# A change to a kernel

A Trainium2 kernel in raw Bass. Each change is traced through the code before it is run; then its result is given, and at the end why.

## The inputs

From the reference program:

~~~python
D_MODEL = 1024
BATCH = 1
SEQ = 256
DEPTH = 2
N_MIXERS = 4
GRID_W = 64
CONV_K = 5
NORM_EPS = 1e-6
GDN_HEADS = 8
GDN_DK = 128
GDN_DV = 128
GDN_CHUNK = 64
GDN_QK = GDN_HEADS * GDN_DK
GDN_V = GDN_HEADS * GDN_DV
GDN_CONV_CH = 2 * GDN_QK + GDN_V
GDN_IN = GDN_CONV_CH + GDN_V + 4 * GDN_HEADS
SSD_INNER = 2 * D_MODEL
SSD_HEADDIM = 64
SSD_HEADS = SSD_INNER // SSD_HEADDIM
SSD_GROUPS = 4
SSD_STATE = 128
SSD_CHUNK = 64
SSD_BC = SSD_GROUPS * SSD_STATE
SSD_CONV_CH = SSD_INNER + 2 * SSD_BC
SSD_IN = SSD_INNER + SSD_CONV_CH + 2 * SSD_HEADS
SWA_HEADS = 16
SWA_KV_HEADS = 4
SWA_HEADDIM = 64
SWA_WINDOW = 128
SWA_IN = (SWA_HEADS + 2 * SWA_KV_HEADS) * SWA_HEADDIM
SWA_OUT = SWA_HEADS * SWA_HEADDIM
ROPE_THETA = 10000.0
NA_HEADS = 16
NA_HEADDIM = 64
NA_ROWS = 8
NA_COLS = 16
NA_WIDTH = NA_HEADS * NA_HEADDIM
NA_IN = 3 * NA_WIDTH
PEER_HEADS = 8
PEER_NKEYS = 128
PEER_EXPERTS = PEER_NKEYS * PEER_NKEYS
PEER_QDIM = 256
PEER_HALF = PEER_QDIM // 2
PEER_TOPK = 16
~~~

The reference program's inputs, by name, type and shape:

~~~text
x: float32 [1, 256, 1024]
norm_mix: float32 [2, 1024]
norm_ffn: float32 [2, 1024]
norm_final: float32 [1024]
gdn_w_in: float32 [1, 1024, 4128]
gdn_conv: float32 [1, 5, 3072]
gdn_a_log: float32 [1, 2, 8]
gdn_dt_bias: float32 [1, 2, 8]
gdn_norm: float32 [1, 128]
gdn_w_out: float32 [1, 1024, 1024]
ssd_w_in: float32 [1, 1024, 5184]
ssd_conv: float32 [1, 5, 3072]
ssd_conv_b: float32 [1, 3072]
ssd_a_log: float32 [1, 2, 32]
ssd_dt_bias: float32 [1, 2, 32]
ssd_d: float32 [1, 32]
ssd_norm: float32 [1, 2048]
ssd_w_out: float32 [1, 2048, 1024]
swa_w_in: float32 [0, 1024, 1536]
swa_sink: float32 [0, 16]
swa_w_out: float32 [0, 1024, 1024]
na_w_in: float32 [0, 1024, 3072]
na_rpb: float32 [0, 16, 15, 31]
na_w_out: float32 [0, 1024, 1024]
peer_w_q: float32 [2, 1024, 2048]
peer_keys: float32 [2, 8, 2, 128, 128]
peer_u: float32 [2, 16384, 1024]
peer_v: float32 [2, 16384, 1024]
~~~

## The kernel

This version passes the check below. Parts that the changes do not touch are left out, as marked.

~~~python
from contextlib import ExitStack
import numpy as np
import concourse.bass as bass
from concourse import mybir
F32 = mybir.dt.float32
F32R = mybir.dt.float32r
U32 = mybir.dt.uint32
ALU = mybir.AluOpType
ACT = mybir.ActivationFunctionType
AX = mybir.AxisListType
P = 128
D = 1024
KD = D // P
T = 256
NT = T // P
EPS = 1e-6
TAPS = 5
GH = 8
GC = 3 * GH
GSYS = 2 * GH * NT
GB = GSYS // 4
LEVELS = 7
SH = 32
SP_ = 64
SG = 4
SR = SH // SG
SI = SH * SP_
SX = SI // P
SC = SX + 2 * SG
PH = 8
HP = 2 * PH
TOPK = 16
NEG = -3.0e38
RING = 4
SPLIT = 4
EARLY = 48
def host_constants():
    j, i = np.arange(P)[:, None], np.arange(P)[None, :]
    rows = [j == i, j <= i, j >= i, j < i, j > i, np.ones((P, P)), np.broadcast_to(i, (P, P))]
    levels = []
    for flip in (False, True):
        for level in range(LEVELS):
            b = 1 << level
            hi, lo = (j, i) if flip else (i, j)
            levels.append((hi // b % 2 == 1) & (lo // b == hi // b - 1))
    return [np.stack([np.asarray(r, np.float32) for r in m], axis=1) for m in (rows, levels)]
C_EYE, C_UPI, C_LOI, C_UPS, C_LOS, C_ONE, C_IOTA, C_ALL = range(8)
def weight_stream(a):
    order = []
    for hf in range(2):
        order += [(("gz", hf, k), a["gdn_z"][hf, k]) for k in range(KD // 2)]
    order += [(("gq", m), a["gdn_qkv"][m]) for m in range(GC)]
    order += [(("go", k), a["gdn_out"][k]) for k in range(GH)]
    tables = []
    def peer(lyr):
        run = [(("pq", lyr, m), a["peer_wq"][lyr, m]) for m in range(HP)]
        tables.append(len(order) + len(run))
        return run + [None] * (2 * P)
    order += peer(0)
    order += [(("sx", m), a["ssd_xbc"][m]) for m in range(SC)]
    for nb in range(SG):
        order += [(("sz", nb, k), a["ssd_z"][nb, k]) for k in range(KD // 2)]
    order += [(("so", k), a["ssd_out"][k]) for k in range(SX)]
    order += peer(1)
    return order, {o[0]: n for n, o in enumerate(order) if o is not None}, tables
def hybrid_encoder(nc, a, out):
    order, at, tables = weight_stream(a)
    ctx = ExitStack()
    with ctx:
# ... lines 70 to 90 left out
        def flat(v, names):
            return v.rearrange(f"p {names} -> p ({names})")
# ... lines 93 to 96 left out
        p_ag = [sb("p_ag_" + s, [P, 2, T], F32R) for s in ("hi", "lo")]
        const = sb("const", [P, C_ALL, P])
        arena = sb("arena", [P, P * T])
# ... lines 100 to 131 left out
        g_pad = flat(g_Y, "s d")[:, 0:4 * 260].rearrange("p (s w) -> p s w", s=4)
        g_acc = flat(g_Y, "s d")[:, 1040:1040 + 4 * T].rearrange("p (s w) -> p s w", s=4)
        g_E = g_feat[:, 2 * GH:3 * GH, :]
# ... lines 135 to 149 left out
        s_dt, s_da, s_ac, s_nac = (tiny(NT, 2 * SH) for _ in range(4))
        over_g = cutter(g_scratch, 512)
        s_z, s_mx, s_ab = (over_g(NT, 2 * SH) for _ in range(3))
        s_ss, s_ms, s_root, s_inv, s_new, s_rstd = (tiny(NT, SG) for _ in range(6))
# ... lines 154 to 157 left out
        s_y = take(NT, SI)
        s_skip = take(NT, SI)
        s_CB = take(SG, NT, 3, P)
        s_pad = take(4, 260)
        s_acc = take(4, T)
        s_E = take(2, NT, 3, P)
# ... lines 164 to 167 left out
        take(EARLY * T)
        p_qT = take(HP, T)
        p_s = take(NT, HP, P)
        p_cand = take(NT * PH, TOPK * TOPK)
        p_kT = flat(p_cand, "h k")[:, 0:HP * P].rearrange("p (h k) -> p h k", h=HP)
        p_hot = flat(p_qT, "h t").rearrange("p (h k) -> p h k", h=NT * PH)
        p_top = take(NT, HP, TOPK)
        p_idx = take(NT, HP, TOPK, dt=U32)
        p_idxf = take(NT, HP, TOPK)
        p_best = take(NT * PH, TOPK)
        p_pos = take(NT * PH, TOPK, dt=U32)
        p_ab = take(2, NT * PH, TOPK, dt=U32)
        p_abf = take(2, NT * PH, TOPK)
        p_key = take(2, NT * PH, TOPK)
        p_gate = take(NT * PH, TOPK)
        p_sum, p_rsum = take(NT * PH), take(NT * PH)
        p_map = arena[:, :].rearrange("p (i t) -> p i t", i=P)
        take = cutter(work, 2304)
        p_T = take(3, T)
        p_A = take(8, P)
        p_B = [flat(v[:, :, :], "s t").rearrange("p (s d) -> p s d", s=4) for v in p_ag]
        p_minus = g_scratch[:, 0:T]
        p_sq = take(4, P)
        p_act = work[:, 0:2 * T].rearrange("p (s t) -> p s t", s=2)
        row = [flat(p[0:SH, :, :], "s t") for p in p_ag]
        pick = sb("pick", [SH, SH], F32R)[:, :]
        x_loaded, small_loaded, gain_loaded = sem("x_loaded"), sem("small_loaded"), sem("gain_loaded")
        const_loaded = sem("const_loaded")
        last_gain_loaded = sem("last_gain_loaded")
        landed = [sem(f"unit_landed{i}") for i in range(RING)]
        hi_ready, lo_ready = sem("hi_ready"), sem("lo_ready")
        half_used = sem("half_used")
        dve_chain = sem("dve_chain")
        n_sq, n_mean, n_rooted, n_h, n_hTps, n_hT = (sem("n_" + s) for s in (
            "squares", "mean", "root", "h", "hT_psum", "hT"))
        row_hi, row_lo, picks, n_hTlo, oT_lo, keys_loaded, s_wg_loaded = sem("row_hi"), sem("row_lo"), sem("picks"), sem("n_hT_lo"), sem("oT_lo"), sem("keys_loaded"), sem("s_wg_loaded")
        x_added = sem("x_added")
        oT_psum, oT_ready, o_ready = sem("oT_psum"), sem("oT_ready"), sem("o_ready")
        SEM = {s: sem(s) for s in (
# ... lines 207 to 215 stand in the diff
        @block.sync
        def _(sp):
            sp.dma_start(x_sb[:, :, :], a["x"]).then_inc(x_loaded, 16)
            def load_unit(n):
                if n >= RING:
                    sp.wait_ge(lo_ready, 2 * (n - RING + 1))
                sp.dma_start(ring[:, n % RING, :], order[n][1]).then_inc(landed[n % RING], 16)
            def load_tables(lyr):
                n0 = tables[lyr]
                U, V = a["peer_u"][lyr], a["peer_v"][lyr]
                def one(k, table, i, it=0, tiles=0):
                    sp.wait_ge(lo_ready, it * 8 + 2 * (n0 + k - RING + 1))
                    src = table[bass.ds(it * tiles + i, 1)].rearrange("a p c -> p (a c)") if tiles else table[i]
                    sp.dma_start(ring[:, (n0 + k) % RING, :], src).then_inc(landed[(n0 + k) % RING], 16)
                for base, table in ((0, U), (EARLY, V)):
                    with sp.Fori(0, EARLY // 4) as it:
                        for q in range(4):
                            one(base + q, table, q, it, 4)
                base, i = 2 * EARLY, EARLY
                one(base, U, i)
                one(base + 1, U, i + 1)
                one(base + 2, V, i)
                with sp.Fori(0, (P - EARLY) // 2 - 1) as it:
                    one(base + 3, U, i + 2, it, 2)
                    one(base + 4, V, i + 1, it, 2)
                    one(base + 5, U, i + 3, it, 2)
                    one(base + 6, V, i + 2, it, 2)
                one(2 * P - 1, V, P - 1)
# ... lines 244 to 257 left out
        def _(pe):
# ... lines 259 to 469 left out
            def ssd():
# ... lines 471 to 475 left out
                last.then_inc(SEM["s_gate_ps"], 1)
                def turn_tok(gi):
                    pe.wait_ge(SEM["s_silued"], 2 * gi + 2)
                    if gi >= 4:
                        pe.wait_ge(SEM["s_toksb"], gi - 3)
# ... lines 481 to 484 left out
                    last.then_inc(SEM["s_tokps"], 1)
                for m in range(SC):
                    if m >= 2:
                        pe.wait_ge(SEM["s_padded"], m - 1)
# ... lines 489 to 491 left out
                pe.wait_ge(SEM["s_da"], 1)
                f, r = slice(0, SH), slice(SH, 2 * SH)
                mm(PS[3][:, 0:32], upper, s_da[:, 0, f])
                mm(PS[3][:, 64:96], ones, s_da[:, 0, f], True, False)
                mm(PS[3][:, 64:96], upper, s_da[:, 1, f], False, True)
                mm(PS[3][:, 96:128], lower, s_da[:, 1, r])
                mm(PS[3][:, 32:64], ones, s_da[:, 1, r], True, False)
                mm(PS[3][:, 32:64], lower, s_da[:, 0, r], False, True)
                mm(PS[2][0:SH, 0:P], s_da[:, 0, f], upper)
                mm(PS[2][0:SH, P:2 * P], s_da[:, 0, f], ones, True, False)
                mm(PS[2][0:SH, P:2 * P], s_da[:, 1, f], upper, False, True)
                mm(PS[2][0:SH, 2 * P:3 * P], s_da[:, 1, r], ones, True, False)
                mm(PS[2][0:SH, 2 * P:3 * P], s_da[:, 0, r], lower, False, True)
                mm(PS[2][0:SH, 3 * P:4 * P], s_da[:, 1, r], lower).then_inc(SEM["s_cum"], 1)
                pe.wait_ge(SEM["s_silued"], SC)
                pe.wait_ge(SEM["s_toksb"], SX // 2)
                for g in range(SG):
                    if g >= 2:
                        pe.wait_ge(SEM["s_cb"], g - 1)
# ... lines 511 to 513 left out
                    last.then_inc(SEM["s_cbps"], 1)
                pe.wait_ge(picks, 2)
                pe.wait_ge(row_lo, 2)
                pe.wait_ge(SEM["s_nac"], 1)
                pe.wait_ge(SEM["s_padded"], SC)
                def spread(h):
                    if h >= 2:
                        pe.wait_ge(SEM["s_e"], h - 1)
                    spread_row(PS[h % 2], h, SH).then_inc(SEM["s_bc"], 1)
                def y_head(h):
                    g, b = h // SR, 2 + 2 * (h // SR % 2)
                    if h % SR == 0 and g >= 2:
                        pe.wait_ge(SEM["s_y"], 2 * (g - 1))
                    pe.wait_ge(SEM["s_m"], h + 1)
# ... lines 528 to 532 left out
                    mm(PS[b + 1][:, o], s_M[:, h % 2, 1, 0, :], x1, False, True).then_inc(SEM["s_yps"], 1)
                def gate_half(h):
                    nb, q, kk = h // SR, h // 2 % (KD // 2), h % 2
                    k = 2 * q + kk
                    if k == 0:
                        pe.wait_ge(SEM["s_zs" if nb else "s_cb"], 2 * nb if nb else SG)
# ... lines 539 to 552 left out
                def turn_y(gi):
# ... lines 554 to 556 left out
                    for kk in range(2):
                        for t in range(NT):
                            k = 2 * gi + kk
                            last = pe.transpose(PS[gi % 4][:, (2 * kk + t) * P:(2 * kk + t + 1) * P],
                                                s_y[:, t, k * P:(k + 1) * P], ident)
# ... lines 562 to 570 left out
            def route(lyr):
                for m in range(HP):
                    if m >= 2:
                        pe.wait_ge(SEM["p_q"], HP * lyr + m - 1)
                    by_channel(("pq", lyr, m), 4 + m % 2, None if m else 2 * lyr + 1)
                pe.wait_ge(SEM["p_q"], HP * (lyr + 1))
                pe.wait_ge(keys_loaded, 16 * (lyr + 1))
                for g in range(8):
                    t, first_head = g // 2 % 2, 8 * (g // 4) + 4 * (g % 2)
                    if g >= 4:
                        pe.wait_ge(SEM["p_s"], 8 * lyr + g - 3)
                    for e in range(4):
                        hp = first_head + e
                        last = mm(PS[2 + g % 4][:, e * P:(e + 1) * P], p_qT[:, hp, t * P:(t + 1) * P], p_kT[:, hp, :])
                    last.then_inc(SEM["p_sps"], 1)
            def hidden(lyr, i, n, it=0, tiles=0):
                if tiles or i >= 2:
                    pe.wait_ge(SEM["p_gelu"], it * tiles + (P * lyr + i - 1))
                columns(PS[i % 2][:, 0:T], n, it, 8)
            def values(lyr, i, n, it=0, tiles=0, first=False, last_one=False):
                pe.wait_ge(SEM["p_ag"], it * tiles + (P * lyr + i + 1))
                rows_of(n, lambda p, t: p_ag[p][:, i % 2, t * P:(t + 1) * P], first, last_one, it, 8)
            def experts(lyr):
# ... lines 594 to 596 left out
                with pe.Fori(0, EARLY // 4 - 1) as it:
                    for i in range(4, 8):
                        hidden(lyr, i, n0 + i, it, 4)
                pe.wait_ge(SEM["p_key"], lyr + 1)
                for e in range(2):
                    for t in range(NT):
                        v = flat(p_key[:, e, t * PH:(t + 1) * PH, :], "h k")
                        pe.transpose(PS[6][:, e * T + t * P:e * T + (t + 1) * P], v, ident)
                for t in range(NT):
                    last = pe.transpose(PS[7][:, t * P:(t + 1) * P], flat(p_gate[:, t * PH:(t + 1) * PH, :], "h k"), ident)
                last.then_inc(SEM["p_Tps"], 1)
                pe.wait_ge(SEM["p_gelu"], P * lyr + EARLY)
                def tokens16(it, first=False):
                    for u in range(16):
                        if not first and u % 4 == 0:
                            pe.wait_ge(SEM["p_mul"], it * 4 + (64 * lyr + u // 4 - 3))
                        if u % 4 == 0:
                            pe.wait_ge(SEM["p_hotB"], it * 4 + (64 * lyr + u // 4 + 1))
                        made = 2 * (u // 4) + u % 2 + 1
                        pe.wait_ge(SEM["p_hot" if u % 4 < 2 else "p_hotS"], it * 8 + (T // 2 * lyr + made))
                        mm(PS[u // 4][:, u % 4 * P:(u % 4 + 1) * P], p_B[u // 4 % 2][:, u % 4, :].bitcast(F32), p_A[:, u % 8, :]
                           ).then_inc(SEM["p_mapps"], 1)
# ... lines 619 to 621 left out
                n1, n2 = n0 + EARLY, n0 + 2 * EARLY
                for i in range(4):
                    values(lyr, i, n1 + i, first=i == 0)
                with pe.Fori(0, EARLY // 4 - 1) as it:
                    for i in range(4, 8):
                        values(lyr, i, n1 + i, it, 4)
                i = EARLY
                pe.wait_ge(SEM["p_mul"], 64 * (lyr + 1))
# ... lines 630 to 632 left out
                with pe.Fori(0, (P - EARLY) // 2 - 1) as it:
# ... lines 634 to 650 left out
        def _(dve):
            chain = [0]
            def link(ins):
                chain[0] += 1
                ins.then_inc(dve_chain, 1)
                dve.wait_ge(dve_chain, chain[0])
# ... lines 657 to 660 left out
            def polish(ms, root, inv, new, rstd, signal=None):
                link(dve.reciprocal(inv, root))
                link(dve.tensor_tensor(new, inv, inv, ALU.mult))
                link(dve.tensor_tensor(new, new, ms, ALU.mult))
                link(dve.tensor_scalar(new, new, -0.5, 1.5, ALU.mult, ALU.add))
                link(dve.tensor_tensor(rstd, inv, new, ALU.mult))
# ... lines 667 to 685 left out
                dve.wait_ge(oT_ready, base + gi + 1)
                b = gi % 4
                dve.tensor_tensor(hT[1][:, 2 * b:2 * b + 2, :], PS[b][:, :].rearrange("p (e t) -> p e t", e=2),
                                  hT[0][:, 2 * b:2 * b + 2, :].bitcast(F32), ALU.subtract).then_inc(oT_lo, 1)
            def rest_of_unit(n, it=0, step=0):
                for hf in range(2):
                    rest_of_half(n, hf, it, step)
            def rest_of_half(n, hf, it=0, step=0):
                dve.wait_ge(hi_ready, it * step + (2 * n + hf + 1))
                s = (2 * n + hf) % SPLIT
                dve.tensor_tensor(w_part[1][:, s, :], ring[:, n % RING, hf * 512:(hf + 1) * 512],
                                  w_part[0][:, s, :].bitcast(F32), ALU.subtract).then_inc(lo_ready, 1)
            def residual(last_unit):
                dve.wait_ge(half_used, 2 * (last_unit + 1))
                for t in range(NT):
                    for hf in range(2):
                        v = x_sb[:, t, hf * 512:(hf + 1) * 512]
                        dve.tensor_tensor(v, PS[4 + 2 * t + hf][:, :], v, ALU.add).then_inc(x_added, 1)
            def conv(m, pad, acc, taps, padded, conved, silued):
                dve.wait_ge(padded, m + 1)
                if m >= 4:
                    dve.wait_ge(silued, m - 3)
                o = acc[:, m % 4, :]
                link(dve.tensor_scalar(o, pad[:, m % 4, 0:T], taps[:, m, 0:1], None, ALU.mult))
                for j in range(1, TAPS):
                    ins = dve.scalar_tensor_tensor(o, pad[:, m % 4, j:j + T], taps[:, m, j:j + 1], o, ALU.mult, ALU.add)
                    if j < TAPS - 1:
                        link(ins)
# ... lines 714 to 721 stand in the diff
                link(dve.tensor_tensor(g_z, logits[:, :, 0:16], rows(g_bias, NT), ALU.add))
                link(dve.tensor_scalar(g_mx, g_z, 0.0, None, ALU.max))
                dve.scalar_tensor_tensor(g_ab, g_mx, -2.0, g_z, ALU.mult, ALU.add).then_inc(SEM["g_gateb"], 1)
                dve.wait_ge(SEM["g_gact"], 1)
                link(dve.tensor_tensor(g_z, g_mx, g_ab, ALU.add))
                dve.scalar_tensor_tensor(g_g, g_z, -1.0, rows(g_nega, NT), ALU.mult, ALU.mult).then_inc(SEM["g_gg"], 1)
                def tok_copy(gi):
                    dve.wait_ge(SEM["g_tokps"], gi + 1)
                    dve.tensor_copy(g_tok[:, :, 2 * gi:2 * gi + 2, :],
                                    PS[4 + gi % 4][:, :].rearrange("p (t e d) -> p t e d", t=NT, e=2)
                                    ).then_inc(SEM["g_toksb"], 1)
                for m in range(GC):
                    conv(m, g_pad, g_acc, g_conv, SEM["g_padded"], SEM["g_conved"], SEM["g_silued"])
                    if m >= 5 and m % 2:
                        tok_copy((m - 5) // 2)
                dve.wait_ge(SEM["g_cum"], 1)
                link(dve.tensor_copy(flat(g_gc, "t c"), PS[3][:, 0:32]))
                dve.tensor_tensor(flat(g_gt, "t c"), PS[3][:, 32:64], flat(g_gc, "t c"), ALU.subtract).then_inc(SEM["g_cumsb"], 1)
                rest_of_rows(0, GH)
                tok_copy(10)
                tok_copy(11)
                dve.wait_ge(SEM["g_sqsum"], GH)
                dve.tensor_scalar(g_ms, g_ss, 1.0, EPS, ALU.mult, ALU.add).then_inc(SEM["g_mean"], 1)
                dve.wait_ge(SEM["g_root"], 1)
                polish(g_ms, g_root, g_inv, g_new, g_rstd)
                dve.wait_ge(SEM["g_toksb"], 12)
                for j in range(4):
                    v = g_tok[:, :, 4 * j:4 * j + 4, :]
# ... lines 750 to 752 left out
                link(dve.tensor_scalar(g_egq, g_eg, P ** -0.5, None, ALU.mult))
                def decay(h):
                    dve.wait_ge(SEM["g_bc"], h + 1)
                    tmp = g_tmp[:, 2 * (h % 2):2 * (h % 2) + 2, :]
                    for c in range(NT):
                        lo = slice(c * P, (c + 1) * P)
                        dve.tensor_scalar(g_E[:, h, lo], PS[h % 2][:, lo], g_gc[:, c, h:h + 1], 0.0, ALU.subtract, ALU.min)
# ... lines 760 to 763 left out
                    dve.tensor_tensor(g_E[:, h, :], g_E[:, h, :], flat(tmp, "c d"), ALU.add).then_inc(SEM["g_logE"], 1)
                def system_rows(h):
                    dve.wait_ge(SEM["g_kq"], h + 1)
                    dve.wait_ge(SEM["g_E"], h + 1)
                    KE, QE, b = g_KE[:, h % 2, :], g_E[:, h, :], PS[2 + h % 2]
                    dve.tensor_tensor(KE, b[:, 0:T], g_E[:, h, :], ALU.mult)
                    dve.scalar_tensor_tensor(QE, b[:, T:2 * T], P ** -0.5, g_E[:, h, :], ALU.mult, ALU.mult).then_inc(SEM["g_KE"], 1)
# ... lines 771 to 808 left out
                for q4 in range(4):
                    d, h0 = q4 // 2, 4 * (q4 % 2)
                    c = 1 - d
                    vp = g_vp[:, 4 * q4:4 * q4 + 4, :]
                    dve.wait_ge(SEM["g_RQ"], q4 + 1)
                    link(dve.tensor_tensor(vp, bank(q4), quad(g_eg, q4, c), ALU.mult))
                    dve.tensor_tensor(vp, g_tok[:, c, 2 * GH + h0:2 * GH + h0 + 4, :], vp, ALU.subtract).then_inc(SEM["g_v1"], 1)
                for q4 in range(4):
                    dve.tensor_tensor(g_inter[:, 4 * q4:4 * q4 + 4, :], bank(4 + q4), quad(g_egq, q4, 1 - q4 // 2),
                                      ALU.mult).then_inc(SEM["g_int"], 1)
                for q4 in range(4):
                    dve.wait_ge(SEM["g_U1"], q4 + 1)
                    dve.tensor_tensor(vn(q4, 1 - q4 // 2), bank(q4), quad(g_beta, q4, 1 - q4 // 2), ALU.mult).then_inc(SEM["g_vn1"], 1)
                dve.wait_ge(SEM["g_int"], 4)
                ss, ms, root, inv, new, rstd = (v[:, 0, :] for v in (g_ss, g_ms, g_root, g_inv, g_new, g_rstd))
                for t in range(NT):
                    for b in (2 * t, 2 * t + 1):
                        dve.wait_ge(SEM["g_Ops"], b + 1)
                        q = (1 - t) * GH + 4 * (b % 2)
                        dve.tensor_tensor(g_o[:, 4 * b:4 * b + 4, :], bank(4 + b), g_inter[:, q:q + 4, :], ALU.add).then_inc(SEM["g_O"], 1)
                    s = slice(t * GH, (t + 1) * GH)
                    dve.wait_ge(SEM["g_osum"], t + 1)
                    dve.tensor_scalar(ms[:, s], ss[:, s], 1.0 / P, EPS, ALU.mult, ALU.add).then_inc(SEM["g_omean"], 1)
                    dve.wait_ge(SEM["g_oroot"], t + 1)
                    polish(ms[:, s], root[:, s], inv[:, s], new[:, s], rstd[:, s])
                    link(dve.tensor_tensor(g_o[:, s, :], g_o[:, s, :], wide(rstd[:, s], P), ALU.mult))
                    if t == 0:
                        dve.wait_ge(SEM["g_gz"], 2)
                    v = flat(g_o[:, s, :], "s d")
                    dve.tensor_tensor(v, v, g_siluz[:, t, :], ALU.mult).then_inc(o_ready, 1)
                for gi in range(4):
# ... lines 840 to 847 stand in the diff
                link(dve.tensor_scalar(s_mx, s_z, 0.0, None, ALU.max))
                dve.scalar_tensor_tensor(s_ab, s_mx, -2.0, s_z, ALU.mult, ALU.add).then_inc(SEM["s_gateb"], 1)
                dve.wait_ge(SEM["s_gact"], 1)
                link(dve.tensor_tensor(s_dt, s_mx, s_ab, ALU.add))
                dve.scalar_tensor_tensor(s_da, s_dt, -1.0, rows(s_nega, NT), ALU.mult, ALU.mult).then_inc(SEM["s_da"], 1)
                def tok_copy(gi):
                    dve.wait_ge(SEM["s_tokps"], gi + 1)
                    dve.tensor_copy(s_tok[:, :, gi * T:(gi + 1) * T],
                                    PS[4 + gi % 4][:, :].rearrange("p (t w) -> p t w", t=NT)).then_inc(SEM["s_toksb"], 1)
                for m in range(SC):
                    conv(m, s_pad, s_acc, s_conv, SEM["s_padded"], SEM["s_conved"], SEM["s_silued"])
                    if m >= 5 and m % 2 and (m - 5) // 2 < SX // 2:
                        tok_copy((m - 5) // 2)
                dve.wait_ge(SEM["s_cum"], 1)
                link(dve.tensor_copy(flat(s_ac, "t c"), PS[3][:, 0:128]))
                dve.tensor_scalar(s_nac, s_ac, -1.0, None, ALU.mult).then_inc(SEM["s_nac"], 1)
                rest_of_rows(1, SH)
                for g in range(SG):
                    dve.wait_ge(SEM["s_cbps"], g + 1)
                    for st in range(NT):
                        v = PS[6 + g % 2][:, st * T + st * P:st * T + (st + 1) * P]
                        w = PS[6 + g % 2][:, st * T + (1 - st) * P:st * T + (2 - st) * P]
                        dve.tensor_tensor(s_CB[:, g, st, 0, :], v, upper, ALU.mult)
                        dve.tensor_tensor(s_CB[:, g, st, 1, :], v, lower, ALU.mult)
                        last = dve.tensor_copy(s_CB[:, g, st, 2, :], w)
                    last.then_inc(SEM["s_cb"], 1)
                dve.wait_ge(SEM["s_cb"], SG)
                def decay(h):
                    dve.wait_ge(SEM["s_bc"], h + 1)
                    if h >= 2:
                        dve.wait_ge(SEM["s_mv"], h - 1)
                    for st in range(NT):
                        for d in range(2):
                            last = dve.tensor_scalar(s_E[:, h % 2, st, d, :], PS[h % 2][:, d * T + st * P:d * T + (st + 1) * P],
                                                     s_ac[:, st, d * SH + h:d * SH + h + 1], 0.0, ALU.subtract, ALU.min)
                    last.then_inc(SEM["s_d"], 1)
                def weigh(h):
                    g = h // SR
                    dve.wait_ge(SEM["s_e"], h + 1)
                    if h >= 2:
                        dve.wait_ge(SEM["s_yps"], h - 1)
                    for st in range(NT):
                        for d in range(2):
                            last = dve.scalar_tensor_tensor(
                                s_M[:, h % 2, st, d, :], s_CB[:, g, st, d, :], s_dt[:, st, d * SH + h:d * SH + h + 1],
                                s_E[:, h % 2, st, d, :], ALU.mult, ALU.mult)
                    last.then_inc(SEM["s_mv"], 1)
                def group_out(g):
                    for lt in range(NT):
                        dve.wait_ge(SEM["s_yps"], SR * (g + 1))
                        v = slice(g * 512, (g + 1) * 512)
                        if lt == 0:
                            dve.wait_ge(SEM["s_skip"], SR * (g + 1))
                        dve.tensor_tensor(s_y[:, lt, v], PS[2 + 2 * (g % 2) + lt][:, :], s_skip[:, lt, v], ALU.add).then_inc(SEM["s_y"], 1)
# ... lines 902 to 910 left out
                        group_out(h // SR - 1)
                weigh(SH - 1)
                gate_rest(SH - 1)
                group_out(SG - 1)
                for t in range(NT):
                    v = s_y[:, t, (SG - 1) * 512:]
                    dve.wait_ge(SEM["s_y"], NT * (SG - 1) + t + 1)
                    dve.wait_ge(SEM["s_zs"], NT * (SG - 1) + t + 1)
                    dve.tensor_tensor(v, v, s_siluz[:, t, (SG - 1) * 512:], ALU.mult).then_inc(SEM["s_yg"], 1)
                dve.wait_ge(SEM["s_ss"], NT * SG)
                dve.tensor_scalar(s_ms, s_ss, 1.0 / 512, EPS, ALU.mult, ALU.add).then_inc(SEM["s_mean"], 1)
                dve.wait_ge(SEM["s_root"], 1)
                polish(s_ms, s_root, s_inv, s_new, s_rstd)
                dve.wait_ge(gain_loaded, 16)
                for g in range(SG):
                    for t in range(NT):
                        v = s_y[:, t, g * 512:(g + 1) * 512]
                        dve.scalar_tensor_tensor(v, v, s_rstd[:, t, g:g + 1], s_gain[:, g * 512:(g + 1) * 512],
                                                 ALU.mult, ALU.mult).then_inc(o_ready, 1)
                for gi in range(SX // 2):
                    rest_of_oT(4, gi)
                residual(at[("so", SX - 1)])
            def top16(rows4):
                def all_four(op):
                    for values, top, idx in rows4:
                        last = op(values, top, idx)
                    return last
                link(all_four(lambda v, top, idx: dve.max(top[:, 0:8], v)))
                all_four(lambda v, top, idx: dve.max_index(idx[:, 0:8], top[:, 0:8], v))
                link(all_four(lambda v, top, idx: dve.match_replace(v, top[:, 0:8], v, NEG)))
                link(all_four(lambda v, top, idx: dve.max(top[:, 8:16], v)))
                all_four(lambda v, top, idx: dve.max_index(idx[:, 8:16], top[:, 8:16], v))
            def route(lyr):
                for g in range(8):
                    t, first_head = g // 2 % 2, 8 * (g // 4) + 4 * (g % 2)
# ... lines 946 to 952 stand in the diff
                second = halves[:, :, 1, :].rearrange("p h (o k) -> p h o k", o=1)
                grid = [P, PH, TOPK, TOPK]
                for t in range(NT):
                    hs = slice(t * PH, (t + 1) * PH)
                    link(dve.tensor_tensor(p_cand[:, hs, :].rearrange("p h (a b) -> p h a b", a=TOPK),
# ... lines 958 to 964 stand in the diff
                link(dve.tensor_scalar(p_ab[:, 1], p_pos, 15, None, ALU.bitwise_and))
                link(dve.tensor_copy(flat(p_abf, "e h k"), flat(p_ab, "e h k")))
                hot = p_hot.rearrange("p h (k a) -> p h k a", a=TOPK)
                idx = p_idxf.rearrange("p t (h e) k -> p (t h) e k", e=2)
                full = [P, NT * PH, TOPK, TOPK]
                lane = const[:, C_IOTA, 0:TOPK].rearrange("p (o q k) -> p o q k", o=1, q=1)
                for e in range(2):
                    place = p_abf[:, e].rearrange("p h (k o) -> p h k o", o=1)
                    link(dve.tensor_tensor(hot, place.to_broadcast(full), lane.to_broadcast(full), ALU.is_equal))
                    names = idx[:, :, e, :].rearrange("p h (o k) -> p h o k", o=1)
                    link(dve.tensor_tensor(hot, hot, names.to_broadcast(full), ALU.mult))
                    link(dve.tensor_reduce(p_key[:, e], hot, AX.X, ALU.add))
                dve.wait_ge(SEM["p_exd"], lyr + 1)
                link(dve.tensor_reduce(p_sum, p_gate, AX.X, ALU.add))
                link(dve.reciprocal(p_rsum, p_sum))
                dve.tensor_tensor(p_gate, p_gate, wide(p_rsum, TOPK), ALU.mult).then_inc(SEM["p_key"], 1)
                dve.wait_ge(SEM["p_Tps"], lyr + 1)
                dve.tensor_copy(flat(p_T[:, 0:2], "e t"), PS[6][:, :])
                dve.tensor_copy(p_T[:, 2], PS[7][:, 0:T])
                dve.tensor_scalar(p_minus, PS[7][:, 0:T], -1.0, None, ALU.mult).then_inc(SEM["p_Tsb"], 1)
                dve.wait_ge(SEM["p_Tsb"], lyr + 1)
                def one_hots(it, q, first):
                    if not first or q >= 2:
                        dve.wait_ge(SEM["p_mapps"], it * 16 + (T * lyr + 4 * q - 4))
                    keys = p_T[:, 1, bass.ds(it * 16 + 4 * q, 4)].rearrange("p (t o) -> p t o", o=1).to_broadcast([P, 4, P])
                    dve.tensor_tensor(p_B[q % 2], rows(iota, 4), keys, ALU.is_equal).then_inc(SEM["p_hotB"], 1)
                    for e in range(2):
                        tok = bass.ds(it * 16 + (4 * q + e), 1)
                        dve.tensor_scalar(p_A[:, 4 * (q % 2) + e, :], iota, p_T[:, 0, tok], p_T[:, 2, tok],
                                          ALU.is_equal, ALU.mult).then_inc(SEM["p_hot"], 1)
                def gate_early(it, q):
                    dve.wait_ge(SEM["p_map"], it * 4 + (64 * lyr + q + 1))
                    v = p_map[:, 0:EARLY, bass.ds(it * 16 + 4 * q, 4)]
                    dve.tensor_tensor(v, PS[q % 4][:, :].rearrange("p (t i) -> p i t", t=4)[:, 0:EARLY, :], v,
                                      ALU.mult).then_inc(SEM["p_mul"], 1)
# ... lines 1000 to 1004 left out
                dve.wait_ge(SEM["p_gelu"], P * lyr + EARLY)
# ... lines 1006 to 1010 left out
            def experts(lyr):
                n0 = tables[lyr]
                n1, n2, n3 = n0 + EARLY, n0 + 2 * EARLY, n0 + 2 * P
                i0 = EARLY
                def parts(i, v, it=0, tiles=0):
                    link_in_loop(dve.tensor_copy(p_ag[0][:, i % 2, :], v), it, tiles, P * lyr + i)
                    dve.tensor_tensor(p_ag[1][:, i % 2, :], v, p_ag[0][:, i % 2, :].bitcast(F32),
                                      ALU.subtract).then_inc(SEM["p_ag"], 1)
                def link_in_loop(ins, it, tiles, count):
                    ins.then_inc(SEM["p_ag_hi"], 1)
                    dve.wait_ge(SEM["p_ag_hi"], it * tiles + (count + 1))
                def early(i, it=0, tiles=0):
                    if tiles or i >= 2:
                        dve.wait_ge(half_used, it * 8 + 2 * (n1 + i - 1))
                    row = flat(p_map[:, bass.ds(it * tiles + i, 1), :], "i t") if tiles else p_map[:, i, :]
                    parts(i, row, it, tiles)
                def late(i, it=0, tiles=0):
                    dve.wait_ge(SEM["p_gelu"], it * tiles + (P * lyr + i + 1))
                    row = flat(p_map[:, bass.ds(it * tiles + i, 1), :], "i t") if tiles else p_map[:, i, :]
                    v = p_act[:, i % 2, :]
                    dve.tensor_tensor(v, v, row, ALU.mult).then_inc(SEM["p_gated"], 1)
                    dve.wait_ge(SEM["p_gated"], it * tiles + ((P - EARLY) * lyr + i - EARLY + 1))
                    parts(i, v, it, tiles)
                dve.wait_ge(SEM["p_mul"], 64 * (lyr + 1))
# ... lines 1035 to 1037 left out
                with dve.Fori(0, EARLY // 4 - 1) as it:
# ... lines 1039 to 1041 left out
                for i in range(EARLY - 4, EARLY):
                    rest_of_unit(n1 + i + 2)
                    if i + 2 < EARLY:
# ... lines 1045 to 1050 left out
                with dve.Fori(0, (P - EARLY) // 2 - 2) as it:
# ... lines 1052 to 1074 left out
            for t in range(NT):
                ins = dve.scalar_tensor_tensor(x_sb[:, t, :], x_sb[:, t, :], n_rstd[:, t:t + 1], last_gain, ALU.mult, ALU.mult)
            ins.then_inc(SEM["finished"], 1)
        @block.scalar
        def _(act):
# ... lines 1080 to 1120 left out
            def gdn():
# ... lines 1122 to 1135 left out
                act.wait_ge(SEM["g_pads"], 1)
                for m in range(GC):
# ... lines 1138 to 1141 left out
                    copy(g_pad[:, m % 4, 2:2 + T], PS[m % 2][:, 0:T]).then_inc(SEM["g_padded"], 1)
# ... lines 1143 to 1165 left out
                for h in range(GH):
                    act.wait_ge(SEM["g_logE"], h + 1)
                    act.activation(g_E[:, h, :], g_E[:, h, :], ACT.Exp).then_inc(SEM["g_E"], 1)
# ... lines 1169 to 1195 left out
            def ssd():
                act.activation(s_nega, s_alog, ACT.Exp)
                act.wait_ge(SEM["s_gateb"], 1)
                softplus_tail(s_ab, SEM["s_gexp"], 1).then_inc(SEM["s_gact"], 1)
                def silu(m):
                    act.wait_ge(SEM["s_conved"], m + 1)
                    act.activation(s_feat[:, m, :], s_acc[:, m % 4, :], ACT.Silu, bias=s_cbias[:, m:m + 1]).then_inc(SEM["s_silued"], 1)
                act.wait_ge(SEM["s_pads"], 1)
                for m in range(SC):
                    split_half(at[("sx", m)] + 2, 0)
                    act.wait_ge(half_used, 2 * (at[("sx", m)] + 1))
                    if m >= 4:
                        act.wait_ge(SEM["s_conved"], m - 3)
                    copy(s_pad[:, m % 4, 2:2 + T], PS[m % 2][:, 0:T]).then_inc(SEM["s_padded"], 1)
# ... lines 1210 to 1213 left out
                act.wait_ge(SEM["s_cum"], 1)
                rows_out(SH)
                act.wait_ge(SEM["s_nac"], 1)
                act.wait_ge(SEM["s_toksb"], SX // 2)
                def group_gate(g):
                    act.wait_ge(half_used, 2 * (at[("sz", g, 3)] + 1))
                    for t in range(NT):
                        act.activation(s_siluz[:, t, g * 512:(g + 1) * 512], PS[6 + t][:, :], ACT.Silu).then_inc(SEM["s_zs"], 1)
                def group_squares(g):
                    for t in range(NT):
                        act.wait_ge(SEM["s_yg"], 2 * g + t + 1)
                        act.activation(s_junk, s_y[:, t, g * 512:(g + 1) * 512], ACT.Square,
                                       accum_out=s_ss[:, t, g:g + 1]).then_inc(SEM["s_ss"], 1)
                        act.wait_ge(SEM["s_ss"], 2 * g + t + 1)
                for h in range(SH):
                    act.wait_ge(SEM["s_bc"], h + 1)
                    if h >= 2:
                        act.wait_ge(SEM["s_m"], h - 1)
                    act.wait_ge(SEM["s_d"], h + 1)
                    act.activation(s_E[:, h % 2, 0, 2, :], PS[h % 2][:, P:2 * P], ACT.Exp, bias=s_nac[:, 0, h:h + 1])
                    act.activation(s_E[:, h % 2, 1, 2, :], PS[h % 2][:, T:T + P], ACT.Exp, bias=s_nac[:, 1, SH + h:SH + h + 1])
                    v = s_E[:, h % 2, :, 0:2, :].rearrange("p t e d -> p t (e d)")
                    act.activation(v, v, ACT.Exp).then_inc(SEM["s_e"], 1)
                    o = slice(h * SP_, (h + 1) * SP_)
                    copy(s_skip[:, :, o], s_tok[:, :, o], s_D[:, h:h + 1]).then_inc(SEM["s_skip"], 1)
# ... lines 1239 to 1245 left out
                act.wait_ge(SEM["s_mean"], 1)
                act.activation(s_root, s_ms, ACT.Sqrt).then_inc(SEM["s_root"], 1)
# ... lines 1248 to 1257 left out
            def route(lyr):
                for m in range(HP):
                    split_half(at[("pq", lyr, m)] + 2, 0)
                    act.wait_ge(half_used, 2 * (at[("pq", lyr, m)] + 1))
                    copy(p_qT[:, m, :], PS[4 + m % 2][:, 0:T]).then_inc(SEM["p_q"], 1)
                    split_half(at[("pq", lyr, m)] + 2, 1)
                for g in range(8):
                    t, first_head = g // 2 % 2, 8 * (g // 4) + 4 * (g % 2)
                    act.wait_ge(SEM["p_sps"], 8 * lyr + g + 1)
                    copy(p_s[:, t, first_head:first_head + 4, :], PS[2 + g % 4][:, :].rearrange("p (e k) -> p e k", e=4)).then_inc(SEM["p_s"], 1)
            def experts(lyr):
                n0 = tables[lyr]
                n1, n2, n3 = n0 + EARLY, n0 + 2 * EARLY, n0 + 2 * P
                i0 = EARLY
                def early(i, it=0, tiles=0):
                    split_half(n0 + i + 2, 0, it, 8)
                    act.wait_ge(half_used, it * 8 + 2 * (n0 + i + 1))
                    o = flat(p_map[:, bass.ds(it * tiles + i, 1), :], "i t") if tiles else p_map[:, i, :]
                    act.activation(o, PS[i % 2][:, 0:T], ACT.Gelu).then_inc(SEM["p_gelu"], 1)
                    split_half(n0 + i + 2, 1, it, 8)
                def late(i, n, it=0, tiles=0):
                    split_half(n + 2, 0, it, 8)
                    act.wait_ge(half_used, it * 8 + 2 * (n + 1))
                    if tiles or i >= i0 + 2:
                        act.wait_ge(SEM["p_ag"], it * tiles + (P * lyr + i - 1))
                    act.activation(p_act[:, i % 2, :], PS[i % 2][:, 0:T], ACT.Gelu).then_inc(SEM["p_gelu"], 1)
# ... lines 1284 to 1286 left out
                with act.Fori(0, EARLY // 4 - 2) as it:
                    for i in range(4, 8):
                        early(i, it, 4)
                act.wait_ge(SEM["p_ex"], lyr + 1)
                act.activation(p_gate, p_gate, ACT.Exp).then_inc(SEM["p_exd"], 1)
                for i in range(EARLY - 4, EARLY):
                    early(i)
                def weighed_rows(it, q, first):
                    for e in range(2):
                        tok = bass.ds(it * 16 + (4 * q + 2 + e), 1)
                        act.wait_ge(SEM["p_sq"], it * 4 + (64 * lyr + q + 1))
                        act.activation(p_A[:, 4 * (q % 2) + 2 + e, :], p_sq[:, 2 * (q % 2) + e, :], ACT.Relu,
                                       bias=p_T[:, 2, tok], scale=p_minus[:, tok]).then_inc(SEM["p_hotS"], 1)
                def late_map(it, q):
                    act.wait_ge(SEM["p_mapps"], it * 16 + (T * lyr + 4 * q + 4))
                    copy(p_map[:, EARLY:P, bass.ds(it * 16 + 4 * q, 4)],
                         PS[q % 4][:, :].rearrange("p (t i) -> p i t", t=4)[:, EARLY:P, :]).then_inc(SEM["p_map"], 1)
# ... lines 1304 to 1308 left out
                act.wait_ge(SEM["p_Tsb"], lyr + 1)
# ... lines 1310 to 1313 left out
                with act.Fori(0, EARLY // 4) as it:
# ... lines 1315 to 1319 left out
                with act.Fori(0, (P - EARLY) // 2 - 2) as it:
# ... lines 1321 to 1342 left out
        def _(pool):
# ... lines 1344 to 1365 left out
            def early_experts(lyr, start):
                rest_of_units(start, tables[lyr] + 2)
                with pool.Fori(0, EARLY // 4) as it:
                    for q in range(4):
                        rest_of_unit(tables[lyr] + 2 + q, it, 8)
                def squares(it, q, first):
                    if not first or q >= 2:
                        pool.wait_ge(SEM["p_mapps"], it * 16 + (T * lyr + 4 * q - 4))
                    key = p_T[:, 0, bass.ds(it * 16 + (4 * q + 2), 2)].rearrange("p (t o) -> p t o", o=1).to_broadcast([P, 2, P])
                    v = p_sq[:, 2 * (q % 2):2 * (q % 2) + 2, :]
                    pool.tensor_tensor(v, rows(iota, 2), key, ALU.subtract).then_inc(SEM["p_dist"], 1)
                    pool.wait_ge(SEM["p_dist"], it * 4 + (64 * lyr + q + 1))
                    pool.tensor_tensor(v, v, v, ALU.mult).then_inc(SEM["p_sq"], 1)
                pool.wait_ge(SEM["p_Tsb"], lyr + 1)
# ... lines 1380 to 1409 left out
            QE = g_E.rearrange("p h (c i) -> p h c i", c=NT)
# ... lines 1411 to 1420 left out
            pool.wait_ge(SEM["s_silued"], SC)
            pool.dma_start(s_gain, a["ssd_norm"].partition_broadcast(P)).then_inc(gain_loaded, 16)
            for h in range(SH):
                pool.wait_ge(SEM["s_e"], h + 1)
                if h >= 2:
                    pool.wait_ge(SEM["s_yps"], h - 1)
                off = s_M[:, h % 2, :, 2, :]
                pool.tensor_tensor(off, s_CB[:, h // SR, :, 2, :], s_E[:, h % 2, :, 2, :], ALU.mult).then_inc(SEM["s_off"], 1)
                pool.wait_ge(SEM["s_off"], h + 1)
                dt = flat(s_dt, "t c")[:, h:h + 3 * SH + 1:3 * SH]
                pool.tensor_tensor(off, off, wide(dt, P), ALU.mult)
                pool.wait_ge(SEM["s_mv"], h + 1)
                m = s_M[:, h % 2]
                pool.tensor_tensor(m[:, :, 0, :], m[:, :, 0, :], m[:, :, 1, :], ALU.add).then_inc(SEM["s_m"], 1)
                if h > SR and h % SR == 4:
                    g = h // SR - 1
                    for t in range(NT):
                        pool.wait_ge(SEM["s_zs"], 2 * g + t + 1)
                        pool.wait_ge(SEM["s_y"], 2 * g + t + 1)
                        v = s_y[:, t, g * 512:(g + 1) * 512]
                        pool.tensor_tensor(v, v, s_siluz[:, t, g * 512:(g + 1) * 512], ALU.mult).then_inc(SEM["s_yg"], 1)
# ... lines 1442 to 1491 left out
~~~

## The check

Each version is built for the chip and then run in the instruction-level simulator with its race detector on. The run must end, and the outputs must be finite and agree with the reference within bounds. A version can fail by a data race, a semaphore race, a deadlock, NaN or inf, wrong values, a read of memory that it has not written, or a refusal by the build. The simulator fills memory that was never written with NaN and refuses most reads of bytes that still belong to an earlier tile.

## Change 1, to the kernel above

~~~diff
--- before.py
+++ after.py
@@ -207,9 +207,9 @@
             "g_gate_ps g_zs g_pads g_padded g_conved g_silued g_gateb g_gact g_gexp g_gg g_betas g_cum g_cumsb g_exps "
             "g_tokps g_toksb g_sqsum g_mean g_root g_qk g_backps g_backsb g_bc g_dexp g_logE g_E g_kq g_KE g_A g_P g_mask g_Yps g_Y "
             "g_Zps g_TT g_Tps g_T g_kS g_U0 g_vn0 g_S1ps g_S1 g_RQ g_v1 g_int g_U1 g_vn1 g_Ops g_O g_osum g_omean g_oroot g_gz "
-            "s_gate_ps s_gateb s_gexp s_pads s_mv s_yg s_zs s_padded s_conved s_silued s_gact s_sp s_da s_cum s_nac s_tokps s_toksb s_skip "
-            "s_cbps s_cb s_cbl s_bc s_d s_e s_off s_m s_yps s_y s_ss s_mean s_root "
-            "p_qps p_q p_sps p_s p_top p_ex p_exd p_key p_Tps p_Tsb p_hot p_hotS p_hotB p_dist p_sq p_mapps p_map p_mul p_gelu p_gated p_ag_hi p_ag "
+            "s_gate_ps s_gateb s_gexp s_pads s_mv s_yg s_zs s_padded s_conved s_silued s_gact s_da s_cum s_nac s_tokps s_toksb s_skip "
+            "s_cbps s_cb s_bc s_d s_e s_off s_m s_yps s_y s_ss s_mean s_root "
+            "p_q p_sps p_s p_ex p_exd p_key p_Tps p_Tsb p_hot p_hotS p_hotB p_dist p_sq p_mapps p_map p_mul p_gelu p_gated p_ag_hi p_ag "
             "finished stored").split()}
         N_SMALL = 11
         block = ctx.enter_context(nc.Block())
@@ -714,8 +714,7 @@
                     else:
                         ins.then_inc(conved, 1)
             def gdn():
-                link(dve.memset(flat(g_pad, "s w"), 0.0))
-                dve.memset(g_E[:, 0, 0:1], 0.0).then_inc(SEM["g_pads"], 1)
+                dve.memset(flat(g_pad, "s w"), 0.0).then_inc(SEM["g_pads"], 1)
                 dve.wait_ge(SEM["g_gate_ps"], 1)
                 dve.wait_ge(small_loaded, 16 * N_SMALL)
                 logits = PS[2][:, 0:64].rearrange("p (t c) -> p t c", t=NT)
@@ -840,8 +839,7 @@
                     rest_of_oT(0, gi)
                 residual(at[("go", GH - 1)])
             def ssd():
-                link(dve.memset(flat(s_pad, "s w"), 0.0))
-                dve.memset(s_E[:, 0, 0, 0, 0:1], 0.0).then_inc(SEM["s_pads"], 1)
+                dve.memset(flat(s_pad, "s w"), 0.0).then_inc(SEM["s_pads"], 1)
                 dve.wait_ge(SEM["s_gate_ps"], 1)
                 logits = PS[2][:, 0:128].rearrange("p (t c) -> p t c", t=NT)
                 link(dve.tensor_tensor(s_z, logits, rows(s_bias, NT), ALU.add))
@@ -946,7 +944,6 @@
                     dve.wait_ge(SEM["p_s"], 8 * lyr + g + 1)
                     top16([(p_s[:, t, hp, :], p_top[:, t, hp, :], p_idx[:, t, hp, :])
                            for hp in range(first_head, first_head + 4)])
-                link(dve.memset(p_sum, 0.0))
                 link(dve.tensor_copy(flat(p_idxf, "t h k"), flat(p_idx, "t h k")))
                 halves = p_top.rearrange("p t (h e) k -> p (t h) e k", e=2)
                 first = halves[:, :, 0, :].rearrange("p h (k o) -> p h k o", o=1)
@@ -958,7 +955,6 @@
                                            first[:, hs].to_broadcast(grid), second[:, hs].to_broadcast(grid), ALU.add))
                 for r0 in range(0, NT * PH, 4):
                     top16([(p_cand[:, r, :], p_best[:, r, :], p_pos[:, r, :]) for r in range(r0, r0 + 4)])
-                link(dve.memset(p_rsum, 0.0))
                 dve.tensor_tensor(p_gate, p_best, p_best[:, :, 0:1].to_broadcast([P, NT * PH, TOPK]),
                                   ALU.subtract).then_inc(SEM["p_ex"], 1)
                 link(dve.tensor_scalar(p_ab[:, 0], p_pos, 4, None, ALU.logical_shift_right))
~~~

### Trace

1. Hunks in the diff's order.
- Names hunk: drops semaphores `s_sp`, `s_cbl`, `p_qps` and `p_top`.
- `gdn()`: the memset of `g_pad` loses its `link` and carries the `g_pads` increment; the one-element memset of `g_E[:, 0, 0:1]` goes.
- `ssd()`: the same shape, for `s_pad`, `s_pads` and `s_E[:, 0, 0, 0, 0:1]`.
- `route()`, first place: `link(dve.memset(p_sum, 0.0))` goes, between the score `top16` calls and the copy of `p_idx` to `p_idxf`.
- `route()`, second place: `link(dve.memset(p_rsum, 0.0))` goes, between the candidate `top16` calls and the `p_gate` subtraction.

2. Semaphore names. Is a dropped name still looked up? The printed code uses `SEM["p_q"]`, `SEM["p_sps"]`, `SEM["p_s"]`, `SEM["p_ex"]`, `SEM["s_cb"]`, `SEM["s_cbps"]` and the like, all still listed. No printed line looks up any of the four dropped names. `p_top` remains as a tile, `p_top = take(NT, HP, TOPK)`, which is a separate Python name. Lines left out could hold a lookup, which the print cannot settle. Nothing shown fails here.

3. `g_pads`. It was raised once per run, on the second memset, and now is raised once, on the memset of `g_pad`. The waiter is `act.wait_ge(SEM["g_pads"], 1)`, followed by `copy(g_pad[:, m % 4, 2:2 + T], ...)`. The increment now sits on the instruction that writes the whole of `g_pad`, so its value 1 means the zeros have landed. The Trainium skill's PSUM page states that updates attached to an engine instruction fire on its completion.
   Does the vector engine read the pad columns without a wait of its own? `conv` for m = 0 begins `dve.wait_ge(padded, m + 1)`. That count comes from the scalar engine's copy, which comes after its wait on `g_pads`. The chain memset, `g_pads`, copy, `g_padded`, conv is complete for columns 0, 1, 258 and 259 as well as for the middle. For m = 4 slot 0 is reused, and only columns 2 to 257 are rewritten, so the zeros stand. Closed by the wait on `padded`.

4. `g_E[:, 0, 0:1]`. Was the lost write the only one before a read? `decay(0)` writes `g_E[:, 0, lo]` for c = 0 and c = 1, columns 0 to 127 and 128 to 255, which covers element 0. The first printed reads that follow, the add raising `g_logE` and the scalar engine's `Exp` after `g_logE >= 1`, come after that write. The zero was overwritten in full, so no value depends on it.

5. `s_pads` and `s_E`. `dve.memset(flat(s_pad, "s w"), 0.0).then_inc(SEM["s_pads"], 1)` covers 4 x 260 elements, and the waiter is `act.wait_ge(SEM["s_pads"], 1)` ahead of the copies into `s_pad`. `conv` waits for `s_padded`. For head 0, `s_E[:, 0, 0, 0, :]` is written by `decay(0)` with st = 0, d = 0 before `s_d` reaches 1, and the `Exp` waits for `s_d`. Slot 0 is written again at h = 2. Closed in the same way. The vector engine's next instruction after this memset writes `s_z` from PSUM bank 2 and is linked, so the lost `link` hides no read of `s_pad` there.

6. `dve_chain` counts. `link` computes its threshold from `chain[0]` at build time, so removing links renumbers every later one consistently. The printed waits on `dve_chain` are only those in `link`. No count is left hanging.

7. `route()`, first place. `top16` issues, in order: linked `dve.max` into `top[:, 0:8]`; unlinked `max_index` into `idx[:, 0:8]`; linked `match_replace`; linked `dve.max` into `top[:, 8:16]`; and last `all_four(lambda v, top, idx: dve.max_index(idx[:, 8:16], top[:, 8:16], v))`, with neither increment nor wait.
   For g = 0, the last four `max_index` are followed by the next call's linked `dve.max`. The wait on that later instruction holds back everything behind it, and queue order puts the earlier ones ahead of it. The middle trip g = 3 closes alike: its `idx` tails are covered by the links of g = 4.
   For g = 7: t = 7 // 2 % 2 = 1, first_head = 8 * 1 + 4 * 1 = 12, so the tail writes `p_idx[:, 1, 12:16, 8:16]`. No further `top16` on scores follows.

8. What now follows g = 7? In the old text, `link(dve.memset(p_sum, 0.0))` raised `dve_chain` and waited for it, so the copy issued only after an instruction behind the four `max_index` had completed. In the new text the next instruction is `link(dve.tensor_copy(flat(p_idxf, "t h k"), flat(p_idx, "t h k")))`. It reads all of `p_idx`, including `p_idx[:, 1, 12:16, 8:16]`. Its `link` waits after the copy, not before it.
   Does an earlier wait cover the tail? The last one before the copy is that of the linked `dve.max` into `top[:, 8:16]`, issued ahead of the four `max_index`; its value says nothing about them. `dve.wait_ge(SEM["p_s"], 8 * lyr + g + 1)` concerns the scalar engine's copies.

9. Does queue order on the vector engine suffice? The Trainium skill's VectorE page says the drain between operations does not make a same-engine read-after-write safe, and that a read of the tail just written came back stale without a semaphore. It reports that one intervening operation removed the effect in its measurements, yet for hp = 15 there is no intervening operation: the fourth `max_index` is directly followed by the copy. The write of `p_idx[:, 1, 15, 8:16]` and its read have no semaphore between them. That is an unordered pair, on layer 0 already, on every schedule.

10. `route()`, second place. The last `top16` there is r0 = 12, whose tail writes `p_pos[:, 12:16, 8:16]` unlinked. The `p_gate` subtraction reads `p_best`, whose last write is the linked `dve.max`, so that read is ordered. The subtraction raises `p_ex` but the vector engine does not wait for it. Then `link(dve.tensor_scalar(p_ab[:, 0], p_pos, 4, None, ALU.logical_shift_right))` reads all of `p_pos` with no wait since the tail. One operation stands between, but no semaphore does. A second unordered pair.

11. Are the zeros in `p_sum` and `p_rsum` missed? `tensor_reduce` writes `p_sum` and `reciprocal` writes `p_rsum` in full before they are read, both linked. No value is lost; only the two fences were.

12. Weighing. The pads and dropped zeros close. The two removed links were the sole waits behind the tails of `top16`. The `p_idx` pair is met first, is certain, and is of the kind a race detector reports before a wrong value could reach an output; the `p_pos` pair would come next. The forecast is a data race between `max_index` and the copy to `p_idxf`.

Verdict before the run: it fails with a data race (chance of passing: 4 in 100).

### Result

The version failed with a data race.

~~~text
RaceCondition: Single-core race (core 0)
READ(arena) without proper synchronization with prior op WRITE(arena) which is DVE instruction #541, but this READ is only synchronized with DVE instructions through #540.
Prior Instruction I-7700 : DVE MaxIndex wait:S[dve_chain]>=156 out=[dt.uint32@arena_set+25544:[[32768, 128], [1, 8]]] in=[dt.float32@arena_set+25032:[[32768, 128], [1, 8]], dt.float32@arena_set+19968:[[32768, 128], [1, 128]]] 
Current Instruction I-7704 : DVE TensorCopy out=[dt.float32@arena_set+25600:[[32768, 128], [1, 512]]] in=[dt.uint32@arena_set+25088:[[32768, 128], [1, 512]]]  update:S[dve_chain]++1
~~~

## Trying a fix

Steps 8 and 9 found it. Prior write #541 (I-7700) starts at 25544 = 25088 + 28 * 16 + 8, `p_idx[:, 1, 12, 8:16]`: the tail's first `max_index`. I-7704 is the copy, synchronized only through #540. Linking `top16`'s last line also covers step 10's `p_pos` pair.

~~~diff
--- before.py
+++ after.py
@@ -938,5 +938,5 @@
                 link(all_four(lambda v, top, idx: dve.match_replace(v, top[:, 0:8], v, NEG)))
                 link(all_four(lambda v, top, idx: dve.max(top[:, 8:16], v)))
-                all_four(lambda v, top, idx: dve.max_index(idx[:, 8:16], top[:, 8:16], v))
+                link(all_four(lambda v, top, idx: dve.max_index(idx[:, 8:16], top[:, 8:16], v)))
             def route(lyr):
                 for g in range(8):
~~~

`all_four` returns the fourth `max_index`, so each `top16` call now ends with an increment and a wait behind all four tail writes, before either the `p_idx` or the `p_pos` read. `link` counts at build time, so later thresholds follow, and its own engine has already issued the increment, so no deadlock arises. The dropped memsets stay dropped. The remaining risk is a fault in the SSD part or in later code that the first race hid. Chance of passing: 95 in 100.

The patched version passed the check.

The run confirms that the reported pair is gone and that the race detector found nothing behind it; the patched version was not run on a chip. The patch cures the fault and keeps the whole change. It adds more order than needed: the `p_idx` and `p_pos` reads need a wait behind two of the twelve `top16` calls per layer. The other ten give up queueing the next `dve.max` behind the tail. No run showed the `p_pos` pair alone.

## Why change 1 failed

The race detector decides it: a read after a write on that engine needs a wait that covers the write, or an explicit drain between them; the VectorE page of the Trainium skill says that the drain between operations does not make it safe. Before the change, `link(dve.memset(p_sum, 0.0))` stood between the tail and the copy and waited behind all four writes. The zeros were useless, but the wait was not.

On a chip the rule is broken too, yet harm is unclear: the page saw one intervening operation remove staleness. Only the hp = 15 write directly precedes the copy, and its words come last in `p_idx`. Not run on a chip.

The trace in hindsight. Steps 7 to 9 decided it. The message names head 12; step 9 singled out hp = 15, which belongs to the same set of four.

Step 12 is false in "the sole waits behind the tails of `top16`": tails of g = 0 to 6 are covered by the next call's links, as step 7 said, and those of r0 = 0 to 8 likewise, so this holds for the final tails, g = 7 and r0 = 12.

The failing run stopped before the `p_pos` pair of step 10; the patched version orders it with the same `link` line in `top16`. Step 2 left unseen lookups of the dropped names open; the build got past them.

To carry over. When a linked VectorE instruction whose result seems useless is removed, check which unlinked writes its wait was covering, and whether the next read of those bytes on the same engine still has a semaphore wait behind the last writer.
